# A change to a kernel

A Trainium2 kernel in Tile. Each change is traced through the code before it is run; then its result is given, and at the end why.

## The inputs

From the reference program:

~~~python
D_MODEL = 2048
BATCH = 1
SEQ = 256
DEPTH = 1
DEC_BATCH = 8
DEC_SEQ = 4
PAST_LEN = 2048
PAGE_SIZE = 128
A_WIDTH = D_MODEL // 2
N_HEADS_A = 4
DV_A = A_WIDTH // N_HEADS_A
DK_A = DV_A // 2
B_WIDTH = D_MODEL - A_WIDTH
DK_B = 128
N_HEADS_B = B_WIDTH // DK_B
DV_B = B_WIDTH // N_HEADS_B
D_FF = 5504
CONV_W = 3
CHUNK = 64
EPS = 1e-5
ALPHA = (2 * DEPTH) ** 0.25
BETA = (8 * DEPTH) ** -0.25
PROJ_SIZES = (N_HEADS_A * DK_A, N_HEADS_A * DK_A, A_WIDTH, N_HEADS_A, N_HEADS_A, A_WIDTH,
              N_HEADS_B * DK_B, N_HEADS_B * DK_B, B_WIDTH, B_WIDTH)
D_IN = sum(PROJ_SIZES)
kernel_name = 'hymba_mlstm_hgrn2_convffn_deepnorm_adaln_step'
_first_inputs = setup_inputs
_narrow_inputs = setup_inputs
~~~

The reference program's inputs, by name, type and shape:

~~~text
x_prompt: float32 [1, 256, 2048]
x_sample: float32 [8, 4, 2048]
state_mlstm_C: float32 [1, 8, 4, 128, 256]
state_mlstm_n: float32 [1, 8, 4, 128]
state_mlstm_m: float32 [1, 8, 4]
state_hgrn_S: float32 [1, 8, 8, 128, 128]
cache_ffn_conv: float32 [1, 8, 2, 5504]
c_prompt: float32 [1, 2048]
c_sample: float32 [8, 2048]
hgrn_lb_logits: float32 [2, 1024]
w_ada: float32 [1, 2048, 12288]
b_ada: float32 [1, 12288]
w_in: float32 [1, 2048, 7176]
b_gate_a: float32 [1, 2, 4]
norm_a: float32 [1, 1024]
norm_b: float32 [1, 1024]
w_out: float32 [1, 2048, 2048]
ln1_g: float32 [1, 2048]
ln1_b: float32 [1, 2048]
w_up: float32 [1, 2048, 11008]
conv_w: float32 [1, 3, 5504]
conv_b: float32 [1, 5504]
w_down: float32 [1, 5504, 2048]
ln2_g: float32 [1, 2048]
ln2_b: float32 [1, 2048]
~~~

## The kernel

This version passes the check below. Parts that the changes do not touch are left out, as marked.

~~~python
from contextlib import ExitStack
import numpy as np
import concourse.bacc as bacc
import concourse.bass as bass
import concourse.tile as tile
from concourse import mybir
from concourse.bass_utils import run_bass_kernel_spmd
F32 = mybir.dt.float32
F32R = mybir.dt.float32r
U8 = mybir.dt.uint8
AF = mybir.ActivationFunctionType
ALU = mybir.AluOpType
PSUM = bass.MemoryType.PSUM
P = 128
D = 2048
KT = 16
TP = 256
NB = 8
TS = 4
T = TP + NB * TS
SP0 = T - P
HA, HB = 4, 8
DVA = 256
DFF = 5504
NF = DFF // P
EPS = 1e-5
ALPHA = 2.0 ** 0.25
BIG = 3.0e38
GK = 8
NT = 72
NL = 3
NH = 4
NR = 4
NA = 3
WIDTH = 3
SPACING = 5
KG = (2, 2, 4, 4, 4)
NSPLIT = 28
NUP = 3
LEVELS = (1, 2, 4, 8, 16, 32, 64)
CHUNKS = (15, 14, 14)
PK = {}
_o = 0
for _n, _w in (("b_ada", 96), ("norm_a", 8), ("norm_b", 8), ("ln1_g", 16), ("ln1_b", 16), ("ln2_g", 16),
               ("ln2_b", 16), ("conv_w", 3 * NF), ("conv_b", NF), ("lb", 16)):
    PK[_n] = (_o, _o + _w)
    _o += _w
NPK = _o
CC = {}
_o = 0
for _n, _w in (("ident", P), ("i4", 32), ("ii4", 9), ("bm3", NB), ("cap", 416), ("dmask", T)):
    CC[_n] = (_o, _o + _w)
    _o += _w
NCC = _o
def _constants():
    c = np.zeros((P, NCC), np.float32)
    def put(name, a):
        c[: a.shape[0], CC[name][0]:CC[name][1]] = a
    p = np.arange(P)
    put("ident", np.eye(P, dtype=np.float32))
    t = np.arange(TP)
    tok = SP0 + p
    ts = TP + np.arange(NB * TS)
    same = (tok[:, None] >= TP) & ((tok[:, None] - TP) // TS == (ts[None, :] - TP) // TS)
# ... lines 65 to 69 left out
    put("i4", np.tile(np.eye(32, dtype=np.float32), (4, 1)))
    put("ii4", np.tile(np.eye(32, 9, dtype=np.float32), (4, 1)))
# ... lines 72 to 75 left out
    rows[:, 1] = np.where(first, -BIG, 0.0)
    lm = np.zeros((P, len(LEVELS), T // 2), np.float32)
    for i, m in enumerate(LEVELS):
        def pair(s, u):
            return (s // (2 * m) == u // (2 * m)) & (s % (2 * m) < m)
        r = p[p % (2 * m) >= m]
        lm[:, i, :P] = np.tile(pair(p[:, None], r[None, :]), (1, 2))
# ... lines 83 to 86 left out
WIN_ORDER = []
for _g in range(4):
    WIN_ORDER += [("a", _g), ("b", 2 * _g), ("b", 2 * _g + 1)]
Y_ORDER = [k for kind, h in WIN_ORDER for k in ((2 * h, 2 * h + 1) if kind == "a" else (8 + h,))]
O_QA, O_KA, O_VA, O_IA, O_FA, O_OA, O_FB, O_QB, O_VB, O_GB = (
    0, 512, 1024, 2048, 2052, 2056, 3080, 4104, 5128, 6152)
def head_cols(kind, h):
    if kind == "a":
        return [O_QA + h * P, O_KA + h * P, O_VA + h * DVA, O_VA + h * DVA + P, O_OA + h * DVA, O_OA + h * DVA + P]
    return [O_FB + h * P, O_QB + h * P, O_VB + h * P, O_GB + h * P]
class K:
    def __init__(self, ctx, tc, i, o):
        self.ctx, self.tc, self.nc, self.i, self.o = ctx, tc, tc.nc, i, o
        self.n = 0
    def nm(self, s):
        self.n += 1
        return f"{s}_{self.n}"
    def tt(self, out, a, b, op, eng=None):
        (eng or self.nc.vector).tensor_tensor(out=out, in0=a, in1=b, op=op)
    def stt(self, out, a, s, b, op0, op1):
        self.nc.vector.scalar_tensor_tensor(out=out, in0=a, scalar=s, in1=b, op0=op0, op1=op1)
    def tsc(self, out, a, s1, s2, op0, op1=None, eng=None):
        kw = {} if op1 is None else {"op1": op1}
        (eng or self.nc.vector).tensor_scalar(out=out, in0=a, scalar1=s1, scalar2=s2, op0=op0, **kw)
    def act(self, out, a, f, **kw):
        self.nc.scalar.activation(out, a, f, **kw)
    def mm(self, out, lhsT, rhs, start, stop, **kw):
        self.nc.tensor.matmul(out, lhsT, rhs, start=start, stop=stop, **kw)
    def ps(self, w, tag="sd"):
        return self.psum.tile([P, w], F32, tag=tag, name=self.nm(tag), bufs={"mm": 2, "ad": 1, "sd": 5}[tag])
    def t288(self, dt=F32):
        return self.misc.tile([P, T], dt, tag="t", name=self.nm("t"), bufs=NT)
    def pk(self, name, j, n=1):
        a = PK[name][0] + j
        return self.pks[:, a:a + n]
    def cst(self, name, rows=P):
        a, b = CC[name]
        return self.cs[:rows, a:b]
    def split(self, src, hi=None, lo=None):
        hi = self.t288(F32R) if hi is None else hi
        lo = self.t288(F32R) if lo is None else lo
        self.nc.scalar.copy(hi, src)
        self.tt(lo, src, hi.bitcast(F32), ALU.subtract)
        return hi, lo
    def queue_weights(self):
        i, q = self.i, []
        for g, ks in enumerate(KG):
            if g == len(KG) - 1:
                q.append(i["w_gate"])
            q += [i[f"w_in_a{g}"][p] for p in range(NSPLIT * ks // GK)]
# ... lines 137 to 139 left out
        q += [i["w_out_b"][z, p] for z in range(2) for p in range(KT // 2)]
        q += [i["w_up_a"][g, p] for g in range(4) for p in range(NUP)]
        j = 0
        for c, nk in enumerate(CHUNKS):
            for n in range(2 * max(j, NUP), 2 * (j + nk)):
                q += [i["w_up_b"][n - 2 * NUP][:, z * GK:(z + 1) * GK] for z in range(2)]
            j += nk
            for n in range(KT):
                q += [i[f"w_down{c}"][n][:, :GK], i[f"w_down{c}"][n][:, GK:]]
        self.wq = q
        self.w_raw, self.w_hi, self.w_lo, self.w_used = [], [], [], 0
    def load_to(self, n):
        while len(self.w_raw) < min(n, len(self.wq)):
            src = self.wq[len(self.w_raw)]
            raw = self.wp.tile([P, 1024], F32, tag="raw", name=self.nm("raw"), bufs=NR)
            w = int(np.prod(src.shape[1:]))
            self.nc.sync.dma_start(raw[:, :w], src.rearrange("p a c -> p (a c)") if len(src.shape) == 3
                                   else src.rearrange("p a b c -> p (a b c)"))
            self.w_raw.append((raw, w))
    def high_to(self, n):
        while len(self.w_hi) < min(n, len(self.wq)):
            self.load_to(len(self.w_hi) + 1)
            raw, w = self.w_raw[len(self.w_hi)]
            hi = self.wp.tile([P, 1024], F32R, tag="whi", name=self.nm("whi"), bufs=NH)
            self.nc.scalar.copy(hi[:, :w], raw[:, :w])
            self.w_hi.append(hi)
    def low_to(self, n):
        while len(self.w_lo) < min(n, len(self.wq)):
            self.high_to(len(self.w_lo) + 1)
            (raw, w), hi = self.w_raw[len(self.w_lo)], self.w_hi[len(self.w_lo)]
            lo = self.wp.tile([P, 1024], F32R, tag="wlo", name=self.nm("wlo"), bufs=NL)
            self.tt(lo[:, :w], raw[:, :w], hi[:, :w].bitcast(F32), ALU.subtract)
            self.w_lo.append(lo)
    def granule(self):
        n = self.w_used
        self.w_used += 1
        self.low_to(n + NL - 1)
        self.high_to(n + NH - 1)
        self.load_to(n + NL + NR - 1)
        return self.w_hi[n], self.w_lo[n]
    def products(self, ps, hl, c0, xs, first, last, w=P):
        hi, lo = hl
        for q, (xh, xl) in enumerate(xs):
            c = slice(c0 + q * w, c0 + (q + 1) * w)
            self.mm(ps, hi[:, c], xh, first and q == 0, False)
            self.mm(ps, hi[:, c], xl, False, False)
            self.mm(ps, lo[:, c], xh, False, last and q == len(xs) - 1)
    def project(self, xs):
        ps = self.ps(T, "mm")
        for k in range(0, len(xs), GK):
            part = xs[k:k + GK]
            self.products(ps, self.granule(), 0, part, k == 0, k + GK >= len(xs))
            self.slot()
        return ps
    def tick(self):
        for g in list(self.bg):
            if next(g, self) is self:
                self.bg.remove(g)
    def slot(self):
        self.tick()
        self.credit += self.rate
        while self.credit >= 1.0:
            self.credit -= 1.0
            self.ada_step()
        self.since += 1
        for g in list(self.active):
            if next(g, self) is self:
                self.active.remove(g)
    def later(self, *fs):
        def run():
            for f in fs:
                f()
                yield
        self.bg.append(run())
    def settle(self):
        while self.bg:
            self.tick()
    def ada_load(self, n):
        while len(self.ad_raw) < min(n, len(self.ad_order) * 4):
            s = len(self.ad_raw)
            raw = self.wp.tile([P, 4, 256], F32, tag="araw", name=self.nm("araw"), bufs=NA)
            blk, z = self.ad_order[s // 4]
            self.nc.sync.dma_start(raw, self.i["w_ada"][blk, z, s % 4])
            self.ad_raw.append(raw)
    def ada_step(self):
        s = self.ad_n
        if s >= 4 * len(self.ad_order):
            return
        self.ad_n += 1
        self.ada_load(s + NA)
        raw = self.ad_raw[s]
        g = s % 4
        if g == 0:
            if self.ad_pend is not None and self.ad_pend[0]:
                next(self.ad_pend[1])
            self.ad_ps = self.ps(256, "sd" if s // 4 % 2 and len(self.h) < KT else "ad")
        for q in range(4):
            self.mm(self.ad_ps[32 * q:32 * q + 32], self.csp[:, 4 * g + q, :], raw[:, q, :], g == 0, g == 3)
        if g == 3:
            self.ad_pend = [True, None]
            self.ad_pend[1] = self.ada_finish(*self.ad_order[s // 4], self.ad_ps, self.ad_pend)
            self.bg.append(self.ad_pend[1])
    def ada_finish(self, blk, z, ps, pend):
        sb = self.misc.tile([P, 256], F32, tag="adsb", name=self.nm("adsb"), bufs=2)
        self.nc.scalar.copy(sb, ps)
        pend[0] = False
        yield
        pt = self.ps(18)
        for q in range(2):
            self.mm(pt[:, 9 * q:9 * q + 9], sb[:, q * P:(q + 1) * P], self.cst("ii4"), True, True)
        yield
        j = 4 * blk + 2 * z
        m = self.mod[:, j:j + 2, :]
        self.tt(m, pt.rearrange("p (a b) -> p a b", b=9),
                self.pk("b_ada", j, 2).unsqueeze(2).to_broadcast([P, 2, 9]), ALU.add)
# ... lines 255 to 259 left out
    def mp(self, which, n):
        return self.mod[:, 16 * which + n, 0:1]
    def ms(self, which, n):
        return self.mod[:, 16 * which + n, 1:9].unsqueeze(2).to_broadcast([P, NB, TS])
    @staticmethod
    def smp(ap):
        return ap[:, TP:T].rearrange("p (b t) -> p b t", t=TS)
    def rstd_of(self, v, pool=False):
        r, q = self.t288(), self.t288()
        self.act(r, v, AF.Ln)
        self.act(r, r, AF.Exp, scale=-0.5)
        if pool:
            eng = self.nc.gpsimd
            self.tt(q, r, v, ALU.mult, eng=eng)
            self.tt(q, q, r, ALU.mult, eng=eng)
            self.tsc(q, q, -0.5, 1.5, ALU.mult, ALU.add, eng=eng)
            self.tt(r, r, q, ALU.mult, eng=eng)
            return r
        self.tt(q, r, v, ALU.mult)
        self.stt(q, q, -0.5, r, ALU.mult, ALU.mult)
        self.stt(r, q, 1.5, r, ALU.add, ALU.mult)
        return r
    def colsum(self, ps, t, k, n):
        j = 32 * (k % 4)
        self.mm(ps[j:j + 32], self.ones[:, :32], t, k < 4, k >= n - 4)
    def total(self, ps):
        sb = self.t288()
        self.nc.scalar.copy(sb, ps)
        out = self.ps(T)
        self.mm(out, self.ones, sb, True, True)
        return out
    def log1pexp(self, src):
        e = self.t288()
        self.act(e, src, AF.Abs)
        self.act(e, e, AF.Exp, scale=-1.0)
        self.act(e, e, AF.Ln, bias=1.0)
        return e
    def run(self):
        nc, tc, ctx, i = self.nc, self.tc, self.ctx, self.i
        self.misc = ctx.enter_context(tc.tile_pool(name="misc", bufs=1))
        self.wp = ctx.enter_context(tc.tile_pool(name="wp", bufs=1))
        self.psum = ctx.enter_context(tc.tile_pool(name="psum", bufs=1, space=PSUM))
        one = self.misc.tile
        self.cs = one([P, NCC], F32, name="cs")
        self.pks = one([P, NPK], F32, name="pks")
        self.mod = one([P, 96, 9], F32, name="mod")
        self.csp = one([P, KT, 32], F32, name="csp")
        self.lm = one([P, len(LEVELS), T // 2], U8, name="lm")
        self.ones = one([P, P], F32, name="ones")
        nc.gpsimd.memset(self.ones, 1.0)
        self.eps = one([P, 1], F32, name="eps")
        nc.gpsimd.memset(self.eps, EPS)
        nc.scalar.preload_act_table_set("natural_log_exp_and_others")
        self.queue_weights()
        self.active, self.bg, self.since, self.credit, self.rate = [], [], 99, 0.0, 0.0
        self.ad_order = [(b, z) for k in range(4) for z in range(2) for b in (k, 4 + k)]
        self.ad_order += [(b, z) for b in range(8, 24) for z in range(2)]
        self.ad_raw, self.ad_n, self.ad_pend, self.h = [], 0, None, []
        self.start()
        self.mixer()
        self.tail()
    def start(self):
        nc, i = self.nc, self.i
        ct = self.t288()[:, :KT * 9].rearrange("p (k c) -> p k c", c=9)
        nc.sync.dma_start(ct, i["ct"])
        xs = self.xs = [self.t288() for _ in range(KT)]
        for k in range(KT):
            nc.sync.dma_start(xs[k], i["xt"][:, k, :])
        self.ada_load(NA)
        a, b = CC["cap"][0], PK["b_ada"][1]
        nc.sync.dma_start(self.cs[:, :a], i["cst"][:, :a])
        nc.sync.dma_start(self.pks[:, :b], i["pk"][:, :b])
        nc.gpsimd.memset(self.csp, 0.0)
        e = self.t288()[:, :KT * 9].rearrange("p (k c) -> p k c", c=9)
        self.act(e, ct, AF.Abs)
        self.act(e, e, AF.Exp, scale=-1.0)
        self.act(e, e, AF.Ln, bias=1.0)
        self.stt(e, ct, 0.0, e, ALU.min, ALU.subtract)
        self.act(e, e, AF.Exp)
        self.tt(self.csp[:, :, 0:9], ct, e, ALU.mult)
        sm = self.ps(T)
        for k in range(KT):
            self.colsum(sm, xs[k], k, KT)
        mu = self.t288()
        self.tsc(mu, self.total(sm), 1.0 / (32 * D), None, ALU.mult)
        self.ada_step()
        self.ada_step()
        sq = self.ps(T)
        for k in range(KT):
            self.tt(xs[k], xs[k], mu, ALU.subtract, eng=nc.gpsimd if k % 3 == 2 else None)
            s = self.t288()
            if k % 4 == 3:
                self.tt(s, xs[k], xs[k], ALU.mult)
            else:
                self.act(s, xs[k], AF.Square)
            self.colsum(sq, s, k, KT)
            if k % 4 == 1:
                self.ada_step()
        var = self.t288()
        self.tsc(var, self.total(sq), 1.0 / (32 * D), EPS, ALU.mult, ALU.add)
# ... lines 360 to 363 left out
        for _ in range(2):
            self.tick()
            self.ada_step()
        k0, done = 0, 0
        for g, ks in enumerate(KG[:-1]):
            while len(self.h) < k0 + ks:
                self.tick()
            nj = GK // ks
            for p in range(NSPLIT // nj):
                hl = self.granule()
                for j in range(nj):
                    ps = self.ps(T, "sd" if j % 2 else "mm")
                    self.products(ps, hl, j * ks * P, self.h[k0:k0 + ks], True, True)
                    self.tick()
                    self.bg.append(self.partial(self.z[nj * p + j], ps, g == 0))
                for _ in range(2 if done < 13 or done % 3 == 0 else 1):
                    self.ada_step()
                done += 1
            k0 += ks
        while len(self.h) < KT:
            self.tick()
    def partial(self, a, ps, first):
        if first:
            self.nc.scalar.copy(a, ps)
        else:
            self.tt(a, a, ps, ALU.add)
        yield
    def hidden(self, k):
        x = self.xs[k]
        hf = self.t288()
        self.tt(x, x, self.rx, ALU.mult)
        self.tsc(hf[:, :TP], x[:, :TP], self.mp(1, k), self.mp(0, k), ALU.mult, ALU.add)
        self.tt(self.smp(hf), self.smp(x), self.ms(1, k), ALU.mult)
        self.tt(self.smp(hf), self.smp(hf), self.ms(0, k), ALU.add)
        yield
        self.h.append(self.split(hf))
    def mixer(self):
        nc, i = self.nc, self.i
        self.y = [None] * KT
        with self.tc.tile_pool(name="side", bufs=1) as side:
            self.side = side
            self.qm = []
            for j in range(2):
                t = side.tile([P, NB, 32], F32, name=f"qm{j}")
# ... lines 408 to 413 left out
            lmf = side.tile([P, len(LEVELS), T // 2], F32, tag="km", name="lmf", bufs=1)
# ... lines 415 to 418 left out
            ps = self.ps(T, "mm")
# ... lines 420 to 422 left out
            todo = []
            pend = [(kh, len(head_cols(*kh))) for kh in WIN_ORDER]
            have = []
            def ready(t):
                have.append(t)
                kh, n = pend[0]
                if len(have) == n:
                    todo.append((self.mlstm if kh[0] == "a" else self.hgrn, kh[1], list(have)))
                    have.clear()
                    pend.pop(0)
            def feed():
                if todo and g not in self.active and len(self.active) < WIDTH and self.since >= SPACING:
                    f, h, zs = todo.pop(0)
                    self.active.append(f(h, zs))
                    self.since = 0
            for p in range(NSPLIT // 2):
                hl = self.granule()
                for j in range(2):
                    ps = self.ps(T, "mm")
                    self.products(ps, hl, j * 512, self.h[12:], True, True)
                    self.tick()
                    self.later(lambda a=self.z[2 * p + j], ps=ps: (self.tt(a, a, ps, ALU.add), ready(a)))
                feed()
                self.slot()
            self.rate = 1.2
            slot = self.slot
            def fed():
                feed()
                slot()
            self.slot = fed
            for n in range(56 - NSPLIT):
                ps = self.project(self.h)
                a = self.t288()
                self.later(lambda a=a, ps=ps: (nc.scalar.copy(a, ps), ready(a)))
            self.r = []
            for n in range(KT):
# ... lines 459 to 462 left out
                nc.scalar.mul(x, x, ALPHA)
                self.later(lambda x=x, ps=ps, n=n: self.gated(x, ps, 2, n))
            self.bg.append(self.constants())
            for p in range(KT // 2):
                hl = self.granule()
                for j in range(2):
                    ps = self.ps(T, "mm")
                    self.products(ps, hl, j * 512, [self.y[k] for k in Y_ORDER[8:12]], True, True)
                    self.tick()
                    self.later(lambda n=2 * p + j, ps=ps: self.gated(self.r[n], ps, 2, n))
                self.slot()
            while todo or self.active:
                self.slot()
            self.settle()
            self.slot = slot
    def hgrn_lb(self):
        side = self.side
        self.lb = side.tile([P, HB], F32, name="lb")
        self.lb1 = side.tile([P, HB], F32, name="lb1")
        m = side.tile([P, HB], F32, name="lbm")
        e = side.tile([P, 2 * HB], F32, name="lbe")
        self.tt(m, self.pk("lb", 0, HB), self.pk("lb", HB, HB), ALU.max)
        for q in range(2):
            self.tt(e[:, q * HB:(q + 1) * HB], self.pk("lb", q * HB, HB), m, ALU.subtract)
# ... lines 487 to 491 left out
    def gates(self, ps):
        nc, i, side = self.nc, self.i, self.side
        H = HA
        row = lambda: self.t288()[:H]
        bg = side.tile([64, 1], F32, name="bg")
        nc.gpsimd.dma_start(bg, i["bg"])
        m0 = side.tile([H, NB], F32, name="m0")
# ... lines 499 to 502 left out
        rp = side.tile([P, T + 72], F32, name="rp")
        self.rp = rp
        nc.gpsimd.memset(rp, 0.0)
        self.em = side.tile([P, T], F32, name="em")
# ... lines 507 to 519 left out
        self.tt(L, L, e, ALU.subtract)
        self.stt(xf, xf, 0.0, L, ALU.min, ALU.subtract)
        b, g, gm, M = row(), row(), row(), row()
        nc.vector.tensor_tensor_scan(out=b, data0=rmul, data1=xf, initial=0.0, op0=ALU.mult, op1=ALU.add)
        yield
        self.tt(g, logi, b, ALU.subtract)
        nc.vector.tensor_copy(gm, g)
        self.tt(self.smp(gm)[:, :, 0], self.smp(g)[:, :, 0], m0, ALU.max)
        nc.vector.tensor_tensor_scan(out=M, data0=radd, data1=gm, initial=0.0, op0=ALU.add, op1=ALU.max)
        yield
        r4 = rp[:H]
        self.tsc(r4[:, :T], M, -1.0, None, ALU.mult)
        bc = lambda ap: ap.unsqueeze(2).to_broadcast([H, NB, TS])
        self.tt(r4[:, T:T + 32].rearrange("p (b t) -> p b t", t=TS), bc(m0), self.smp(M), ALU.subtract)
        self.tt(r4[:, T + 32:T + 40], m0, self.smp(M)[:, :, TS - 1], ALU.subtract)
# ... lines 535 to 543 left out
        mo = side.tile([H, 1 + NB], F32, name="mo")
# ... lines 545 to 555 left out
        self.gt = side.tile([P, 5, H], F32, name="gt")
        nc.vector.tensor_copy(self.gt, tp.rearrange("p (a b) -> p a b", b=H))
    def to_token_major(self, src, bank):
        for q, t0 in enumerate((0, P, SP0)):
            self.nc.tensor.transpose(bank[:, q * P:(q + 1) * P], src[:, t0:t0 + P], self.cst("ident"))
    def diagonal(self):
        qm = self.qm[self.nq % len(self.qm)]
        self.nq += 1
        qd = qm.rearrange("p b t -> p (b t)")
        return qm, bass.AP(tensor=qd.tensor, offset=qd.offset, ap=[qd.ap[0], [32 + TS, NB], [1, TS]])
    def carried(self, qm, st, w):
        cp = self.ps(w)
        for b in range(NB):
            j = 32 * (b % 4)
            self.mm(cp[j:j + 32], qm[:, b, :], st[:, b, :], b < 4, b >= 4)
        return cp
    def triple(self):
        return self.side.tile([P, 3, 32], F32, tag="tri", name=self.nm("tri"), bufs=5)
    @staticmethod
    def x3(ap):
        return ap.unsqueeze(1).to_broadcast([P, 3, 32])
    def stack(self, out, src):
        self.nc.tensor.transpose(out[:96], src.rearrange("p a b -> p (a b)"), self.cst("ident"))
    def stacked(self, tp, part):
        t = self.side.tile([96, P], F32R, tag="stk", name=self.nm("stk"), bufs=6)
        self.nc.scalar.copy(t, tp[:96])
        r = slice(32 * part, 32 * part + 32)
        self.tt(t[r], tp[r], t[r].bitcast(F32), ALU.subtract)
        return t
    def masked(self, t):
        vm = self.side.tile([96, NB, P], F32R, tag="km", name=self.nm("vm"), bufs=1)
        self.tt(vm, t.bitcast(F32).unsqueeze(1).to_broadcast([96, NB, P]),
                self.cst("bm3", 96).unsqueeze(2).to_broadcast([96, NB, P]), ALU.mult, eng=self.nc.gpsimd)
        return vm
    def outer(self, k3, vm, x):
        u = self.ps(512)
        self.mm(u, k3, vm[:, 4 * x:4 * x + 4, :], True, True)
        return u
    def update(self, st, decay, u, x):
        for b in range(4 * x, 4 * x + 4):
            self.stt(st(b), st(b), decay(b), u[:, (b % 4) * P:(b % 4 + 1) * P], ALU.mult, ALU.add)
    def mlstm(self, h, z):
        nc, side = self.nc, self.side
        q, k, v0, v1, o0, o1 = z
        SC = float(P) ** -0.5
        c0 = side.tile([P, NB, DVA + 1], F32, tag="c0", name=self.nm("c0"), bufs=1)
        nc.sync.dma_start(c0, self.i["c0"][h])
        vs = side.tile([P, 3, DVA + 1], F32, tag="vsa", name=self.nm("vs"), bufs=1)
# ... lines 604 to 617 left out
        dm = side.tile([P, 416], F32, tag="s416", name=self.nm("dm"), bufs=4)
        cap = self.cst("cap")
        for a, b, t0, g in ((0, TP, 0, 0), (TP, 384, P, 1), (384, 416, TP, 2)):
            self.stt(dm[:, a:b], bc[:, t0:t0 + b - a], self.gt[:, g, h:h + 1], cap[:, a:b], ALU.add, ALU.min)
        qm, qd = self.diagonal()
        self.stt(qd, self.smp(q), SC, bc[:, T:T + 32].rearrange("p (b t) -> p b t", t=TS), ALU.mult, ALU.mult)
        sc = side.tile([P, NB], F32, tag="sc", name=self.nm("sc"), bufs=2)
# ... lines 625 to 638 left out
        kw = side.tile([P, 2, P], F32, tag="kw", name=self.nm("kw"), bufs=2)
# ... lines 640 to 649 left out
        ci = side.tile([P, DVA + 1], F32, tag="cia", name=self.nm("ci"), bufs=1)
# ... lines 651 to 661 left out
        def attend(lhs, lci):
            o = self.ps(T)
            self.mm(o[:, 0:TP], lhs(0), s[:, 0:TP], True, False)
            self.mm(o[:, P:TP], lhs(1), s[:, TP:384], False, False)
            self.mm(o[:, TP:T], lhs(2), s[:, 384:416], False, False)
            self.mm(o[:, TP:T], lci, self.cst("i4"), False, True)
            return o
        den = attend(lambda a: self.ones, ci[:, DVA:DVA + 1].to_broadcast([P, P]))
        yield
        co = side.tile([P, DVA + 1], F32, tag="co", name=self.nm("co"), bufs=1)
# ... lines 672 to 674 left out
        self.act(rd, den, AF.Abs)
        self.stt(lse[0], o0, 0.0, lse[0], ALU.min, ALU.subtract)
        self.stt(lse[1], o1, 0.0, lse[1], ALU.min, ALU.subtract)
        for g in lse:
            self.act(g, g, AF.Exp)
# ... lines 680 to 682 left out
        yield
        self.tt(rd, rd, eb, ALU.max)
        nc.vector.reciprocal(rd, rd)
        ce = lambda e: lambda b: c0[:, b, e * P:(e + 1) * P]
        dc = lambda b: sc[:, b:b + 1]
        self.update(ce(0), dc, u, 0)
        os = [attend(lambda a, e=e: vs[:, a, e * P:(e + 1) * P], ci[:, e * P:(e + 1) * P]) for e in range(2)]
        yield
        hs, sqs = [], []
# ... lines 692 to 708 left out
        na = side.tile([P, 2 * NB], F32, tag="na", name=self.nm("na"), bufs=2)
# ... lines 710 to 728 left out
    def hgrn(self, h, z):
# ... lines 730 to 734 left out
        c, k = self.t288(), self.t288()
        self.stt(c, f, 0.0, lse, ALU.min, ALU.subtract)
        self.stt(k, f, 0.0, lse, ALU.max, ALU.add)
        self.act(c, c, AF.Exp)
        self.act(k, k, AF.Exp, scale=-1.0)
# ... lines 740 to 744 left out
        def v4(ap, m):
            w = T if m < TS else TP
            return ap[:, :w].rearrange("p (n z m) -> p n z m", z=2, m=m)
        xs = {}
        def decays(m):
            x = xs[m] = self.t288()
            c4, x4 = v4(c, m), v4(x, m)
            self.act(x4[:, :, 1, :], c4[:, :, 1, :], AF.Exp)
            if m == 1:
                nc.gpsimd.tensor_copy(x4[:, :, 0, :], v4(k, m)[:, :, 0, :])
            else:
                end = c4[:, :, 0, m - 1:m].to_broadcast(list(c4[:, :, 0, :].shape))
                self.tt(x4[:, :, 0, :], end, c4[:, :, 0, :], ALU.subtract)
                self.act(x4[:, :, 0, :], x4[:, :, 0, :], AF.Exp)
        def weigh(m):
            x4, c4 = v4(xs[m], m), v4(c, m)
            end = c4[:, :, 0, m - 1:m].to_broadcast(list(c4[:, :, 0, :].shape))
            self.tt(c4[:, :, 1, :], c4[:, :, 1, :], end, ALU.add)
            self.tt(x4[:, :, 1, :], x4[:, :, 1, :], v4(q, m)[:, :, 1, :], ALU.mult)
            if m > 1:
                self.tt(x4[:, :, 0, :], x4[:, :, 0, :], v4(k, m)[:, :, 0, :], ALU.mult, eng=nc.gpsimd)
        def scores(m):
            x = xs.pop(m)
            if m == P:
                p = self.ps(P)
                self.mm(p, x[:, :P], x[:, P:TP], True, True)
                return p
            w = (T if m < TS else TP) // 2
            p = self.ps(w)
            x4 = v4(x, m)
# ... lines 775 to 780 left out
        def select(m, p):
            as3 = lambda ap: ap.rearrange("p (n m) -> p n m", m=m)
            w = (T if m < TS else TP) // 2
            nc.vector.copy_predicated(v4(a, m)[:, :, 1, :], as3(self.lm[:, LEVELS.index(m), :w]), as3(p))
        vs = side.tile([P, 3, P], F32, tag="vs", name=self.nm("vs"), bufs=WIDTH)
# ... lines 786 to 790 left out
        a = side.tile([P, 416], F32, tag="s416", name=self.nm("a"), bufs=4)
# ... lines 792 to 801 left out
        eb = side.tile([P, 2, NB, TS], F32, tag="eb", name=self.nm("eb"), bufs=WIDTH)
# ... lines 803 to 805 left out
        s0 = side.tile([P, NB, P], F32, tag="s0", name=self.nm("s0"), bufs=2)
# ... lines 807 to 827 left out
        ci = side.tile([P, P], F32, tag="ci", name=self.nm("ci"), bufs=WIDTH)
# ... lines 829 to 845 left out
        yield
        st = lambda b: s0[:, b, :]
        dc = lambda b: eb[:, 0, b, TS - 1:TS]
        select(32, p)
        weigh(P)
# ... lines 851 to 863 left out
        nc.scalar.copy(a[:, T:T + P], p)
        self.stt(lg, g, 0.0, lg, ALU.min, ALU.subtract)
        self.act(lg, lg, AF.Exp)
        kt = self.ps(TP)
        for x in range(2):
            nc.tensor.transpose(kt[:, x * P:(x + 1) * P], kw[:, x * P:(x + 1) * P], self.cst("ident"))
        yield
        kwt = side.tile([P, 2, P], F32, tag="kw", name=self.nm("kwt"), bufs=2)
        nc.scalar.copy(kwt, kt.rearrange("p (a b) -> p a b", b=P))
        self.tt(lg, lg, g, ALU.mult, eng=nc.gpsimd)
        o = self.ps(T)
        a0 = bass.AP(tensor=a.tensor, offset=a.offset, ap=[a.ap[0], [T, 2], [1, P]])
        self.mm(o[:, 0:TP], vs[:, 0, :], a0, True, False)
        self.mm(o[:, P:TP], vs[:, 1, :], a[:, P:TP], False, False)
        self.mm(o[:, TP:T], vs[:, 2, :], a[:, TP:T], False, False)
        self.mm(o[:, TP:T], ci, self.cst("i4"), False, True)
        yield
        of, sq = self.t288(), self.t288()
        nc.scalar.copy(of, o)
        self.act(sq, of, AF.Square)
        sn = self.ps(P)
        self.mm(sn, kwt[:, 0, :], vs[:, 0, :], True, False)
        self.mm(sn, kwt[:, 1, :], vs[:, 1, :], False, True)
        yield
        so = side.tile([P, P], F32, tag="so", name=self.nm("so"), bufs=1)
        nc.scalar.copy(so, sn)
        nc.gpsimd.dma_start(self.o["sp"][h], so)
        ss = self.ps(T)
        self.mm(ss, self.ones, sq, True, True)
        yield
        var = self.t288()
        self.tsc(var, ss, 1.0 / P, EPS, ALU.mult, ALU.add)
        rs = self.rstd_of(var, pool=True)
        yield
        y = self.t288()
        self.stt(y, of, self.pk("norm_b", h), rs, ALU.mult, ALU.mult)
        self.tt(y, y, lg, ALU.mult)
        self.y[8 + h] = self.split(y)
    def gated(self, r, src, which, n):
        self.stt(r[:, :TP], src[:, :TP], self.mp(which, n), r[:, :TP], ALU.mult, ALU.add)
        t = self.side_t()
        self.tt(t, self.smp(src), self.ms(which, n), ALU.mult)
        self.tt(self.smp(r), self.smp(r), t, ALU.add)
    def side_t(self):
        return self.misc.tile([P, NB, TS], F32, tag="gt", name=self.nm("gt"), bufs=3)
    def moments(self, ws, wq, st):
        nc, r = self.nc, self.r
        pv = self.ps(T)
        for n in range(4):
            while st["ready"] <= n:
                yield
            self.colsum(pv, r[n], n, 4)
        yield
        sb = self.t288()
        nc.scalar.copy(sb, pv)
        yield
        p = self.ps(T)
        self.mm(p, self.ones, sb, True, True)
        yield
        piv = self.t288()
        nc.scalar.mul(piv, p, 1.0 / (32 * 4 * P))
        yield
        s1, s2 = st["sums"] = self.ps(T), self.ps(T)
        squared, centred, k, done = [], 0, 0, 0
        while done < KT:
            for n, s in squared:
                q = slice(32 * (n % 4), 32 * (n % 4) + 32)
                self.mm(s1[q], ws(n), r[n], n < 4, n >= KT - 4)
                self.mm(s2[q], wq(n), s, n < 4, n >= KT - 4)
                done += 1
            squared = []
            while k < min(centred, st["ready"]) and len(squared) < 2:
                s = self.t288()
                self.act(s, r[k], AF.Square)
                squared.append((k, s))
                k += 1
            for eng in (nc.vector, nc.gpsimd):
                if centred < KT:
                    self.tt(r[centred], r[centred], piv, ALU.subtract, eng=eng)
                    centred += 1
            yield
    def closing(self, n, ps, which, st):
        self.gated(self.r[n], ps, which, n)
        yield
        st["ready"] = n + 1
    def pick(self, src, w=None, tag="sd"):
        p = self.ps(T, tag)
        w = self.cst("i4")[:, 0:1] if w is None else w
        self.mm(p, w.to_broadcast([P, P]), src, True, True)
        return p
    def rsqrt(self, v, eps, between=None):
        r, q = self.t288(), self.t288()
        self.act(r, v, AF.Ln, bias=eps)
        self.act(r, r, AF.Exp, scale=-0.5)
        if between:
            between()
        self.stt(q, v, eps, r, ALU.add, ALU.mult)
        self.stt(q, q, -0.5, r, ALU.mult, ALU.mult)
        self.stt(r, q, 1.5, r, ALU.add, ALU.mult)
        return r
    def deviation(self, a1, a2):
        d, v = self.t288(), self.t288()
        self.nc.scalar.mul(d, a1, 1.0 / D)
        self.act(v, a1, AF.Square, scale=1.0 / D)
        self.stt(v, a2, 1.0 / D, v, ALU.mult, ALU.subtract)
        return d, v
    def constants(self):
        nc, one = self.nc, self.misc.tile
        X = mybir.AxisListType.X
# ... lines 973 to 990 left out
            nc.vector.tensor_copy(w[:, :, 1], gz)
            self.tt(q[:, :, 1], gz, gz, ALU.mult)
            self.stt(w[:, :, 2], gz, 2.0, gz, ALU.mult, ALU.mult)
            self.stt(w[:, :, 3], gz, 2.0, bz, ALU.mult, ALU.mult)
        t = self.t288()[:, :4 * KT].rearrange("p (a k) -> p a k", k=KT)
        nc.vector.tensor_copy(t[:, 0], g)
        self.tt(t[:, 1], g, g, ALU.mult)
        self.stt(t[:, 2], g, 2.0, self.bm, ALU.mult, ALU.mult)
        self.tt(t[:, 3], self.bm, self.bm, ALU.mult)
        nc.vector.tensor_reduce(out=self.kd, in_=t, axis=X, op=ALU.add)
        kp = self.ps(4)
        self.mm(kp, self.ones, self.kd, True, True)
        yield
        self.tsc(self.kd, kp, -1.0 / D, None, ALU.mult)
        i4 = self.cst("i4")
        for w, c in ((1, 0), (2, 1), (3, 2)):
            self.stt(self.k4[:, w:w + 1], i4[:, 0:1], self.kd[:, c:c + 1], i4[:, w:w + 1], ALU.mult, ALU.add)
        self.tsc(self.kd[:, 3:4], kp[:, 3:4], 1.0 / D, EPS, ALU.mult, ALU.add)
    def norms(self):
        nc, r = self.nc, self.r
        s1, s2 = self.sums
        c1, c2 = self.t288(), self.t288()
        nc.scalar.copy(c1, s1)
        nc.vector.tensor_copy(c2, s2)
        a1, a2 = self.pick(c1), self.pick(c2)
        col = lambda t, w: t[:, w:w + 1]
        a4, a5 = self.pick(c2, col(self.cst("i4"), 1)), self.pick(c1, col(self.k4, 2))
        a3, a6 = self.pick(c1, col(self.k4, 1)), self.pick(c1, col(self.k4, 3), "mm")
        for _ in range(4):
            self.ada_step()
        d, v = self.deviation(a1, a2)
        def f0(k):
            self.tt(r[k], r[k], d, ALU.subtract, eng=nc.gpsimd)
        def f1(k):
            self.stt(r[k], r[k], self.pk("ln1_g", k), r1, ALU.mult, ALU.mult)
        for k in range(3):
            f0(k)
        e4 = self.t288()
        def between():
            self.tt(e4, a5, d, ALU.mult)
            self.tt(e4, a4, e4, ALU.subtract)
        r1 = self.rsqrt(v, self.eps, between)
        self.tick()
        m2, q = self.t288(), self.t288()
        self.stt(m2, a3, 1.0 / D, r1, ALU.mult, ALU.mult)
        self.act(q, m2, AF.Square)
        self.tt(e4, e4, r1, ALU.mult)
        self.tt(e4, e4, a6, ALU.add)
        self.tt(e4, e4, r1, ALU.mult)
        self.stt(q, e4, 1.0 / D, q, ALU.mult, ALU.subtract)
        r2 = self.rsqrt(q, self.kd[:, 3:4], lambda: [f1(k) for k in range(2)])
        for _ in range(4):
            self.ada_step()
        h2, ts, hf = self.h2, {}, {}
        def f2(k):
            t = ts[k] = self.t288()
            self.stt(t, r[k], self.bm[:, k:k + 1], m2, ALU.add, ALU.subtract)
            self.tt(t, t, r2, ALU.mult)
        def f3(k):
            t = ts.pop(k)
            h = hf[k] = self.t288()
            self.act(h[:, :TP], t[:, :TP], AF.Identity, scale=self.mp(4, k), bias=self.mp(3, k))
            u = self.side_t()
            self.tt(u, self.smp(t), self.ms(4, k), ALU.mult, eng=nc.gpsimd)
            self.tt(self.smp(h), u, self.ms(3, k), ALU.add, eng=nc.gpsimd)
            self.act(r[k], r[k], AF.Identity, scale=ALPHA, bias=self.ba[:, k:k + 1])
        ups = [self.ps(T, "sd" if n % 2 or n > 2 else "mm") for n in range(2 * NUP)]
        base = self.w_used
        todo = [(0, z, p) for z in range(2) for p in range(NUP)] + [(g, 2, p) for g in range(1, 4) for p in range(NUP)]
        self.low_to(base + NUP)
        def product():
            g, z, p = todo.pop(0)
            if z == 2:
                hl, k, nk = self.granule(), 4 * g, 4
            else:
                n = base + p
                hl, k, nk = (self.w_hi[n], self.w_lo[n]), 2 * z, 2
                self.w_used += z
            for j in range(2):
                self.products(ups[2 * p + j], hl, j * 512 + k % 4 * P, h2[k:k + nk], k == 0, k + nk == KT)
        for s in range(KT + 10):
            for f, lag in ((f0, 3), (f1, 2), (f2, 0), (f3, -1)):
                if (3 if f is f0 else 2 if f is f1 else 0) <= s + lag < KT:
                    f(s + lag)
            if 2 <= s < KT + 2:
                h2.append(self.split(hf.pop(s - 2)))
            for _ in range(3 if todo and todo[0][0] == 0 else 1):
                if todo and len(h2) >= 4 * todo[0][0] + (4 if todo[0][1] else 2):
                    product()
            self.tick()
        assert not todo
        return ups
    def tail(self):
        nc, i, r = self.nc, self.i, self.r
        with self.tc.tile_pool(name="fin", bufs=1) as fin:
            st = {"ready": 0}
            pad = lambda ws: lambda n: ws[n // 8][:, n % 8, :]
            self.bg.append(self.moments(pad(self.ws), pad(self.wsq), st))
            for p in range(KT // 2):
                hl = self.granule()
                for j in range(2):
                    ps = self.ps(T, "mm")
                    self.products(ps, hl, j * 512, [self.y[k] for k in Y_ORDER[12:]], True, True)
                    self.tick()
                    self.bg.append(self.closing(2 * p + j, ps, 2, st))
                while self.ad_n < min(8 * 20, 8 * 20 - 14 + 2 * p):
                    self.ada_step()
            while self.ad_n % 4:
                self.ada_step()
            self.settle()
            self.sums = st["sums"]
            self.h2 = h2 = []
            ups = self.norms()
            self.rate = 0.5
            cache = fin.tile([P, NF, NB, 2], F32, name="cache")
            nc.gpsimd.dma_start(cache, i["cache"])
            co = fin.tile([P, NF, 18], F32, name="convo")
            W = TP + 6 * NB
            exts = []
            for j in range(3):
                e = fin.tile([P, W + 2], F32, name=f"ext{j}")
                nc.gpsimd.memset(e[:, 0:2], 0.0)
                exts.append(e)
            def convolve(j, pa, cv, wait=0):
                for _ in range(wait):
                    yield
                ext = exts[j % 3]
                se = ext[:, 2 + TP:].rearrange("p (b t) -> p b t", t=6)
                nc.gpsimd.tensor_copy(se[:, :, 0:2], cache[:, j])
                nc.scalar.copy(ext[:, 2:2 + TP], pa[:, :TP])
                nc.vector.tensor_copy(se[:, :, 2:6], self.smp(pa))
                yield
                self.tsc(cv, ext[:, 0:W], self.pk("conv_w", j), self.pk("conv_b", j), ALU.mult, ALU.add)
                self.stt(cv, ext[:, 1:1 + W], self.pk("conv_w", NF + j), cv, ALU.mult, ALU.add)
                self.stt(cv, ext[:, 2:2 + W], self.pk("conv_w", 2 * NF + j), cv, ALU.mult, ALU.add)
                nc.gpsimd.tensor_copy(co[:, j, 0:2], ext[:, TP:TP + 2])
                nc.gpsimd.tensor_copy(co[:, j, 2:18].rearrange("p (b t) -> p b t", t=2), se[:, :, 4:6])
                yield
                self.act(cv, cv, AF.Gelu)
            def gate(j, cv, pu, ff, wait=0):
                for _ in range(wait):
                    yield
                f = self.t288()
                self.tt(f[:, :TP], cv[:, :TP], pu[:, :TP], ALU.mult)
                cs = bass.AP(tensor=cv.tensor, offset=cv.offset + TP + 2, ap=[cv.ap[0], [6, NB], [1, TS]])
                self.tt(self.smp(f), cs, self.smp(pu), ALU.mult)
                yield
                ff[j] = (self.split(f, *(fin.tile([P, T], F32R, tag="ff", name=self.nm("ff"), bufs=31) for _ in range(2))))
            j0 = 0
            for ci, nk in enumerate(CHUNKS):
                ff = [None] * nk
                for j in range(j0, j0 + nk):
                    cv = fin.tile([P, W], F32, tag="cv", name=self.nm("cv"), bufs=3)
                    if j < NUP:
                        self.bg.append(convolve(j, ups[2 * j], cv, j))
                        self.bg.append(gate(j, cv, ups[2 * j + 1], ff, j + 3))
                        if j == 0:
                            self.tick()
                        continue
                    pa = self.project(h2)
                    self.bg.append(convolve(j, pa, cv))
                    pu = self.project(h2)
                    self.bg.append(gate(j - j0, cv, pu, ff))
                last = ci == len(CHUNKS) - 1
                if ci == 0:
                    while self.ad_n < 8 * 24:
                        self.ada_step()
                if last:
                    st = {"ready": 0}
                    one = lambda n: self.ones[:, :32]
                    self.bg.append(self.moments(one, one, st))
                for n in range(KT):
                    ps = self.ps(T, "mm")
                    self.products(ps, self.granule(), 0, ff[:GK], True, False)
                    self.slot()
                    if n == 0:
                        while None in ff:
                            self.tick()
                    self.products(ps, self.granule(), 0, ff[GK:], False, True)
                    self.slot()
                    if last:
                        self.bg.append(self.closing(n, ps, 5, st))
                    else:
                        self.later(lambda n=n, ps=ps: self.gated(r[n], ps, 5, n))
                j0 += nk
            self.settle()
            nc.gpsimd.dma_start(self.o["conv"], co)
            nc.scalar.preload_act_table_set("natural_log_exp_and_others")
            c1, c2 = self.t288(), self.t288()
            nc.scalar.copy(c1, st["sums"][0])
            nc.vector.tensor_copy(c2, st["sums"][1])
            d, v = self.deviation(self.pick(c1), self.pick(c2))
            rs = self.rsqrt(v, self.eps)
            eng = [nc.gpsimd if k % 3 == 2 else nc.vector for k in range(KT)]
            def scale(k):
                self.tt(r[k], r[k], rs, ALU.mult, eng=eng[k])
            self.tt(d, d, rs, ALU.mult)
            for k in range(3):
                scale(k)
            for k in range(KT):
                self.tt(r[k], r[k], d, ALU.subtract, eng=eng[k])
                if k + 3 < KT:
                    scale(k + 3)
                g, b = self.pk("ln2_g", k), self.pk("ln2_b", k)
                if k > 10 and k % 2:
                    self.tsc(r[k], r[k], g, b, ALU.mult, ALU.add)
                else:
                    self.act(r[k], r[k], AF.Identity, scale=g, bias=b)
                nc.sync.dma_start(self.o["y"][:, k, :], r[k])
def _tiles(w, ncol):
    k = w.shape[0] // P
    return np.ascontiguousarray(w.reshape(k, P, ncol, P).transpose(2, 1, 0, 3))
def _features(a):
    a = np.asarray(a)
    f = a.shape[-1]
    a = a.reshape(a.shape[:-1] + (f // P, P))
    n = a.ndim
    return np.ascontiguousarray(a.transpose((n - 1, n - 2) + tuple(range(n - 2))))
def prepare(inp):
# ... lines 1210 to 1241 left out
    arr["w_up_a"] = np.ascontiguousarray(
        wu[:2 * NUP].reshape(NUP, 2, P, 4, 4, P).transpose(3, 0, 2, 1, 4, 5))
    arr["w_up_b"] = np.ascontiguousarray(wu[2 * NUP:])
    k0 = 0
    for c, nk in enumerate(CHUNKS):
# ... lines 1247 to 1267 left out
OUTS = {
# ... lines 1269 to 1271 left out
def build(arr):
    nc = bacc.Bacc("TRN2", target_bir_lowering=False, num_devices=1)
    i = {k: nc.dram_tensor(k, v.shape, mybir.dt.from_np(v.dtype), kind="ExternalInput").ap() for k, v in arr.items()}
    o = {k: nc.dram_tensor("o_" + k, s, F32, kind="ExternalOutput").ap() for k, s in OUTS.items()}
    with tile.TileContext(nc) as tc:
        with tc.manual_schedule(), ExitStack() as ctx:
            K(ctx, tc, i, o).run()
    return nc
# ... lines 1280 to 1292 left out
def kernel(**inputs):
    arr = prepare(inputs)
    nc = build(arr)
    r = run_bass_kernel_spmd(nc, [arr], core_ids=[0])
    return finish({k: r.results[0]["o_" + k] for k in OUTS})
~~~

## The check

Each version is built for the chip and then run in the instruction-level simulator with its race detector on. The run must end, and the outputs must be finite and agree with the reference within bounds. A version can fail by a data race, a semaphore race, a deadlock, NaN or inf, wrong values, a read of memory that it has not written, or a refusal by the build. The simulator fills memory that was never written with NaN and refuses most reads of bytes that still belong to an earlier tile. Tile gives a tile its slot at its first write; tiles of one tag take their slots in the order in which the code first writes them, while other ready work may be reordered; a deadlock over slots is found when the kernel is built. The race detector takes semaphore waits and drains, with what follows from them, as order. Queue order serves between TensorE's matmuls and transposes, except in the row-tile case below; on another engine it does not order a compute instruction's write after an earlier compute instruction's read, whatever the distance. It also counts as data races, when nothing orders them, two engines on one PSUM bank and 32-partition quadrant, reads included; two matmuls from different row tiles of one tiling mode into one bank and quadrant; and two Pool instructions in which different Q7 cores both read or both write the same 16 partitions, the cores being counted from each operand's start partition. A wait on an engine's compute instruction covers its earlier compute instructions. Most reads of SBUF or PSUM bytes last written under another tensor's name are refused, padding included.

## Change 1, to the kernel above

~~~diff
--- before.py
+++ after.py
@@ -32,6 +32,7 @@
 NH = 4
 NR = 4
 NA = 3
+NPRE = 10
 WIDTH = 3
 SPACING = 5
 KG = (2, 2, 4, 4, 4)
@@ -217,13 +218,16 @@
     def ada_load(self, n):
         while len(self.ad_raw) < min(n, len(self.ad_order) * 4):
             s = len(self.ad_raw)
-            raw = self.wp.tile([P, 4, 256], F32, tag="araw", name=self.nm("araw"), bufs=NA)
+            if 0 <= s - 8 * 20 < NPRE:
+                raw = self.pre.tile([P, 4, 256], F32, tag="apre", name=self.nm("apre"), bufs=NPRE)
+            else:
+                raw = self.wp.tile([P, 4, 256], F32, tag="araw", name=self.nm("araw"), bufs=NA)
             blk, z = self.ad_order[s // 4]
             self.nc.sync.dma_start(raw, self.i["w_ada"][blk, z, s % 4])
             self.ad_raw.append(raw)
     def ada_step(self):
         s = self.ad_n
-        if s >= 4 * len(self.ad_order):
+        if s >= self.ad_stop:
             return
         self.ad_n += 1
         self.ada_load(s + NA)
@@ -315,6 +319,7 @@
         self.ad_order = [(b, z) for k in range(4) for z in range(2) for b in (k, 4 + k)]
         self.ad_order += [(b, z) for b in range(8, 24) for z in range(2)]
         self.ad_raw, self.ad_n, self.ad_pend, self.h = [], 0, None, []
+        self.ad_stop = 8 * 20 - 4
         self.start()
         self.mixer()
         self.tail()
@@ -1016,8 +1021,8 @@
         col = lambda t, w: t[:, w:w + 1]
         a4, a5 = self.pick(c2, col(self.cst("i4"), 1)), self.pick(c1, col(self.k4, 2))
         a3, a6 = self.pick(c1, col(self.k4, 1)), self.pick(c1, col(self.k4, 3), "mm")
-        for _ in range(4):
-            self.ada_step()
+        unit = lambda: (self.tick(), [self.ada_step() for _ in range(4)])
+        unit()
         d, v = self.deviation(a1, a2)
         def f0(k):
             self.tt(r[k], r[k], d, ALU.subtract, eng=nc.gpsimd)
@@ -1030,7 +1035,7 @@
             self.tt(e4, a5, d, ALU.mult)
             self.tt(e4, a4, e4, ALU.subtract)
         r1 = self.rsqrt(v, self.eps, between)
-        self.tick()
+        unit()
         m2, q = self.t288(), self.t288()
         self.stt(m2, a3, 1.0 / D, r1, ALU.mult, ALU.mult)
         self.act(q, m2, AF.Square)
@@ -1038,9 +1043,9 @@
         self.tt(e4, e4, a6, ALU.add)
         self.tt(e4, e4, r1, ALU.mult)
         self.stt(q, e4, 1.0 / D, q, ALU.mult, ALU.subtract)
+        unit()
         r2 = self.rsqrt(q, self.kd[:, 3:4], lambda: [f1(k) for k in range(2)])
-        for _ in range(4):
-            self.ada_step()
+        unit()
         h2, ts, hf = self.h2, {}, {}
         def f2(k):
             t = ts[k] = self.t288()
@@ -1082,7 +1087,8 @@
         return ups
     def tail(self):
         nc, i, r = self.nc, self.i, self.r
-        with self.tc.tile_pool(name="fin", bufs=1) as fin:
+        with self.tc.tile_pool(name="pre", bufs=1) as self.pre:
+            self.ad_stop = 8 * 24
             st = {"ready": 0}
             pad = lambda ws: lambda n: ws[n // 8][:, n % 8, :]
             self.bg.append(self.moments(pad(self.ws), pad(self.wsq), st))
@@ -1095,12 +1101,12 @@
                     self.bg.append(self.closing(2 * p + j, ps, 2, st))
                 while self.ad_n < min(8 * 20, 8 * 20 - 14 + 2 * p):
                     self.ada_step()
-            while self.ad_n % 4:
-                self.ada_step()
+                self.ada_load(8 * 20 + min(NPRE, 2 * p))
             self.settle()
             self.sums = st["sums"]
             self.h2 = h2 = []
             ups = self.norms()
+        with self.tc.tile_pool(name="fin", bufs=1) as fin:
             self.rate = 0.5
             cache = fin.tile([P, NF, NB, 2], F32, name="cache")
             nc.gpsimd.dma_start(cache, i["cache"])
@@ -1166,6 +1172,8 @@
                     if n == 0:
                         while None in ff:
                             self.tick()
+                        if last:
+                            nc.scalar.preload_act_table_set("natural_log_exp_and_others")
                     self.products(ps, self.granule(), 0, ff[GK:], False, True)
                     self.slot()
                     if last:
@@ -1175,7 +1183,6 @@
                 j0 += nk
             self.settle()
             nc.gpsimd.dma_start(self.o["conv"], co)
-            nc.scalar.preload_act_table_set("natural_log_exp_and_others")
             c1, c2 = self.t288(), self.t288()
             nc.scalar.copy(c1, st["sums"][0])
             nc.vector.tensor_copy(c2, st["sums"][1])
~~~

### Trace

1. Hunks in order.
 - `NPRE = 10` is a new constant.
 - `ada_load` sends indices 160 to 169 to tag `apre` in `self.pre` (10 slots of 4 KiB); the rest stay in `araw` (3 slots).
 - `ada_step` stops at `ad_stop`: 156 until the tail, then 192.
 - `norms` gains `unit`, a tick and four steps, at four places.
 - `tail` opens `pre` for the first part, drops the `ad_n % 4` loop and calls `ada_load(8 * 20 + min(NPRE, 2 * p))` on every p. `fin` opens after `norms`.
 - The activation-table preload moves to n == 0 of the last chunk.

2. Counts. `ad_order` has 16 + 32 = 48 entries, so 192 steps, which equals 8 * 24. Group 40 (steps 160 to 163) is block 20, z 0. Since `j = 4 * blk + 2 * z`, blocks 20 to 23 fill `mod` rows 80 to 95, which is `which` 5. `norms` reads `which` 3 and 4, finished by group 39.

3. Can `self.pre` be used before it exists? Before the tail the last permitted step is s = 155; it calls `ada_load(158)`, whose last index is 157. `if 0 <= s - 8 * 20 < NPRE` is false there. Closed by `self.ad_stop = 8 * 20 - 4`.

4. Where does `ad_n` stand at the start of the tail? In the printed part of `start`, 2 + 4 + 2 steps come before the granule loop. That loop has 7 + 7 + 14 + 14 = 42 granules with 13 * 2 + 9 * 2 + 20 = 64 steps, making 72. In `mixer`, 28 projections give 56 slots and the last out-projection loop 8. Lines 459 to 462 are left out, so their slots are not counted. At rate 1.2 the printed 64 slots give 76, a total of 148 before the closing `while todo or self.active` loop and the hidden lines. The cap gives at most 156, so the value lies between about 148 and 156.

5. The tail's p loop with `ad_n` = 156 (the most favourable value): 158 raw tiles exist, indices 0 to 157. Steps 156 and 157 are not yet issued, so two `araw` slots hold unread data and the slot of 155 is free. At p = 0 the bound is min(160, 146) and no step runs. Then `self.ada_load(8 * 20 + min(NPRE, 2 * p))` is `ada_load(160)`: it writes 158 and 159, both outside the `apre` range. Tile 158 takes the slot of 155. Tile 159 must take the slot of 156.

6. When is 156 read? By `self.mm(self.ad_ps[32 * q:32 * q + 32], self.csp[:, 4 * g + q, :], raw[:, q, :], ...)` in step 156. The bounds at p = 0 to 7 are 146, 148, 150, 152, 154, 156, 158 and 160. With `ad_n` = 156 the loop first runs at p = 6, after that trip's granule and products. So the DMA of 159 stands in the code at p = 0 and the read that frees its slot at p = 6.
 With a smaller `ad_n`, such as 150, the loaded count is 152 and the same call writes 152 to 159. Tile 153 already needs the slot of 150, whose read comes at p = 3, so the block begins at once too.

7. Does something between p = 0 and p = 6 need the queue that the blocked DMA occupies? Both `ada_load` and `load_to` use `self.nc.sync.dma_start`. `granule` at index n calls `load_to(n + NL + NR - 1)`, a count of n + 6, so the last index is n + 5. With base the index used at p = 0, weights up to base + 5 are issued before the blocked DMA. Base + 6 is issued at p = 1, behind it.
 At p = 6 `products` reads the high and low parts of base + 6, which come from that raw tile. TensorE has the p = 6 products ahead of step 156. The Trainium skill's DMA page says semaphore waits happen on the issuing sequencer before dispatch, so a waiting DMA holds the later ones on SP.
 The circle is: DMA 159 waits for matmul 156; matmul 156 stands behind the p = 6 products; those need weight base + 6; its DMA stands behind DMA 159.

8. Could the builder put the DMA of base + 6 before that of 159? They have different tags (`raw` and `araw`), so the per-tag order of first writes does not forbid it, and other ready work may be reordered. But the kernel is built under `tc.manual_schedule()`. The passing code emits the release ahead of a reuse in two such places: `ada_load(s + NA)` replaces index s - 1, and `ada_step` calls `next(self.ad_pend[1])` to empty a bank before `self.ad_ps` is allocated. Code order on the queues is the likely reading, and under it the circle does not open. Under free reordering it would.

9. The remaining places. `norms` holds a1, a2, a4, a5 and a3 in the five `sd` banks at the first `unit`. Its tick finds `bg` empty after `settle`, and steps 160 to 163 use the `ad` bank. The second tick only copies out group 40. The first `ps(18)` comes at the third unit, after `deviation` has read a1 and a2. No bank is short.

10. `araw` in `norms`: index 170 comes at s = 168, in the slot of 157, already read. Index 173 comes at s = 171 in the slot of 170, read in step 170. The last `apre` tile, 169, is read in the third unit, before `pre` closes and `fin` opens.

11. The finishes 41 to 43 end by the ticks of s = 0, 1 and 2 in the `norms` loop. The first `product` waits for two entries of `h2`, at s = 3, and `ups` then takes four `sd` and two `mm` banks. There is room.

12. The moved preload: at that point `while None in ff` has run every gate, and each gate follows its `Gelu` in convolve. What follows on ScalarE is Square, Copy, Identity, then Ln and Exp. The earlier phases run those under the same set, and no later `Gelu` exists.

13. `pre` takes 40 KiB and does not coexist with `fin`, whose 31 `ff` tiles alone take 35,712 bytes. With its other tiles `fin` takes more than `pre`, so the former peak does not grow.

14. Weighing: one fault was found, the early `ada_load(160)` at p = 0. With queues in code order it is certain for every `ad_n` in the range. Only reordering of the queues by the builder would avoid it. The forecast is a deadlock over the `araw` slots; should reordering occur, the version would be expected to pass.

Verdict before the run: it deadlocks (chance of passing: 36 in 100).

### Result

The version deadlocked.

~~~text
DeadlockException: Deadlock detected!
Tile araw_1725_8851 (needed by I-8852, InstDMACopy from kernel.py::226) is waiting for a slot of tag 'araw' of pool 'wp' (bufs=3); all of that tag's slots are held by araw_1624_8308, araw_1633_8360, araw_1724_8849.
Tile mm_1772_9066 (needed by I-9067, InstMatmult from kernel.py::115) is waiting for a slot of tag 'mm' of pool 'psum' (bufs=2); all of that tag's slots are held by mm_1760_9016, mm_1768_9045.
If the tiles on a line above must be live at the same time, raise bufs= for their tag or give some of them another tag.
  line 1302, in kernel: nc = build(arr)
  line 1283, in build: with tile.TileContext(nc) as tc:
~~~

## Trying a fix

Steps 5 to 7 found it: with `ad_n` 156, araw_1725 is index 159; holders araw_1624, araw_1633 and araw_1724 are 156, 157 and 158. The blocked mm_1772 line shows the stalled products. Steps 156 and 157 must precede the p = 0 `ada_load`; moving them there keeps the preload spread.

~~~diff
--- before.py
+++ after.py
@@ -1100,5 +1100,5 @@
                     self.tick()
                     self.bg.append(self.closing(2 * p + j, ps, 2, st))
-                while self.ad_n < min(8 * 20, 8 * 20 - 14 + 2 * p):
+                while self.ad_n < min(8 * 20, 8 * 20 - 2 + 2 * p):
                     self.ada_step()
                 self.ada_load(8 * 20 + min(NPRE, 2 * p))
~~~

At p = 0 the bound becomes 158: steps 156 and 157 run, and index 159 takes the slot that 156 has just given up. By p = 1 `ad_n` is 160, and later loads use the ten `apre` slots. The finish of group 39 now meets `moments` earlier, with room in the five `sd` banks. The new order in `norms` and the move from `pre` to `fin` have not run yet; their counts hold on paper. Chance of passing: 86 in 100.

The patched version passed the check.

The run confirms that the circle is gone and that the changed `norms`, `pre` and `fin` pass together; no hunk was tested alone, nor was the version run on a chip. The patch cures the fault and gives up the spread of the last steps up to p = 7. "With `ad_n` 156" rests on left-out lines and is only likely. "Steps 156 and 157 must precede" is too strong: index 159 needs only step 156.

## Why change 1 failed

Where `tc.manual_schedule()` keeps the queues in code order, a slot request may stand in the code only after the read that frees the slot, unless neither that read nor anything ahead of it depends on work queued behind the request. Here DMAs on `nc.sync.dma_start` and the `araw` slots join the two sides. Before the change, after the initial `ada_load(NA)`, the passing kernel called it only as `self.ada_load(s + NA)`. The last new tile then replaced index s - 1, whose read had already been issued, so the loads never ran past the slots.

On a chip. The build stops while the instructions are being ordered, so no program exists and nothing reaches a chip.

The trace in hindsight. Steps 5 to 7 decided it, and they hold. Step 7 follows the circle to p = 6's products; likely TensorE stops one trip sooner, at the second `mm` bank of p = 5. The low split of base + 6, in p = 5's `granule`, precedes on VectorE the `gated` that frees the last bank of p = 4. The circle is the same. Step 4's range rests on left-out lines. The held names narrow it: a starting `ad_n` below 154 would have had its awaited step run before p = 5 stalls, so 154 to 156 fits. Step 8's doubt is settled: the builder did not free the circle by reordering. The failing build never reached a run of what steps 9 to 13 describe; the patched version did, and passed.

To carry over. When a prefetch gains a caller that loads ahead of the consumer, compare the tiles it asks for with the tag's free slots at that point. Then see whether the read that frees the next slot depends, itself or through work ahead of it, on DMAs queued behind the waiting load on the same issuing engine.
